# A change to a kernel

A Trainium2 kernel in raw Bass. Each change is traced through the code before it is run; then its result is given, and at the end why.

## The inputs

From the reference program:

~~~python
D_MODEL = 1024
BATCH = 1
SEQ = 256
DEPTH = 2
CHUNK = 64
HEAD_DIM = 64
D_POOL = D_MODEL // 4
POOL_WINDOWS = (2, 4, 8, 16)
N_POOL_GROUPS = len(POOL_WINDOWS)
POOL_GROUP = D_POOL // N_POOL_GROUPS
D_CHUNK = 3 * D_MODEL // 8
N_CHUNK_HEADS = D_CHUNK // HEAD_DIM
LEFT_CHUNKS = 8
BAND = (LEFT_CHUNKS + 1) * CHUNK
REL_CLIP = 128
D_SB = D_MODEL - D_POOL - D_CHUNK
N_SB_HEADS = D_SB // HEAD_DIM
SB_BLOCK = 128
D_IN = D_POOL + 3 * D_CHUNK + 3 * D_SB
D_FF = ((8 * D_MODEL // 3 + 127) // 128) * 128
N_EXPERTS = 8
TOP_K = 2
D_FF_EXPERT = D_FF
N_DENSE = (DEPTH + 1) // 2
N_MOE = DEPTH // 2
ALPHA = (2.0 * DEPTH) ** 0.25
BETA = (8.0 * DEPTH) ** -0.25
LN_EPS = 1e-5
RMS_EPS = 1e-6
NEG_INF = -1e30
GRID_W = 64
BLOCK = 128
NA_HEADS = 8
NA_ROW_K = 8
NA_COL_K = 16
SW_Q_HEADS = 8
SW_KV_HEADS = 2
SW_WINDOW = 128
DIFF_HEADS = 4
N_BRANCH = 3
BRANCH_W = 512
D_FF_2 = 2816
ROPE_THETA = 10000.0
EPS = 1e-6
NEG = -1e30
A_W = NA_HEADS * HEAD_DIM
B_QW = SW_Q_HEADS * HEAD_DIM
def setup_inputs(seed=0):
    out = dict(first_inputs(seed))
    for name, value in second_inputs(seed + 1).items():
        if name != "x":
            out[name + "_2"] = value
    return out
def setup_inputs(seed=0):
    import zlib
    import numpy as np
    out = dict(_drawn_inputs(seed))
    spreads = {}
    factors = {'pool_scale': 3.155, 'sw_sink_2': 8.0, 'diff_lambda_k1_2': 4.998, 'ffn2_post_g_2': 2.706}
    for name, (base, spread) in spreads.items():
        noise = np.random.default_rng([zlib.crc32(name.encode()), seed]).standard_normal(out[name].shape)
        drawn = base * np.exp(spread * noise) if base else spread * noise
        out[name] = __import__('jax').numpy.asarray(drawn.astype(out[name].dtype))
    for name, factor in factors.items():
        out[name] = (out[name] * factor).astype(out[name].dtype)
    return out
~~~

## The kernel

This version passes the check below. Parts that the changes do not touch are left out, as marked.

~~~python
import math
from contextlib import ExitStack
import numpy as np
import concourse.bass as bass
from concourse import mybir
F32 = mybir.dt.float32
F32R = mybir.dt.float32r
I32 = mybir.dt.int32
U32 = mybir.dt.uint32
BF16 = mybir.dt.bfloat16
ALU = mybir.AluOpType
ACT = mybir.ActivationFunctionType
AX_X = mybir.AxisListType.X
P = 128
D = 1024
S = 256
TT = S // P
KD = D // P
HD = 64
N_LAYERS = 2
FF = 2816
FCH = 256
N_FCH = FF // FCH
N_EXPERTS = 8
# ... lines 25 to 32 left out
D_IN = 2560
# ... lines 34 to 38 left out
RMS_EPS = 1e-6
# ... lines 40 to 97 left out
    earlier = np.broadcast_to(np.tril(np.ones((8, 8)), -1).reshape(1, 64), (P, 64))
    return {"c_slots": slots.astype(np.float32), "c_tokens": np.ascontiguousarray(tokens, dtype=np.float32), "c_masks": masks, "c_causal": causal, "c_rope": rope, "c_pool": pool.astype(np.float32),
            "c_ident": np.eye(P, dtype=np.float32), "c_earlier": np.ascontiguousarray(earlier, dtype=np.float32)}
class Chunk:
    def __init__(self, half, rest):
        self.half, self.rest = half, rest
    def at(self, base):
        return self.half * 2 + (self.rest + base)
    def turns(self, first):
        return self.half + (self.rest // 2 + first)
    def next(self, n=1):
        return Chunk(self.half, self.rest + n)
# ... lines 110 to 115 left out
def program(nc, a, out):
    with ExitStack() as ctx:
        def sb(name, shape, dt=F32):
            return ctx.enter_context(nc.sbuf_tensor(name, shape, dt))
        def sem(name):
            return ctx.enter_context(nc.semaphore(name))
# ... lines 122 to 130 left out
        rows = sb("rows", [P, TT, D_IN])
        raw_a = sb("raw_a", [P, 2, 4096])
        hi_a = sb("hi_a", [P, 2, 4096], F32R)
        lo_a = sb("lo_a", [P, 2, 4096], F32R)
        with nc.sbuf_tensor("mixb", [P, TT, 3072], F32) as mixb:
            pass
        with nc.sbuf_tensor("lo_b", [P, 2, 2048], F32R) as lo_b:
            pass
# ... lines 139 to 146 stand in the diff
        vec = sb("vec", [P, 2, D])
        qkT = sb("qkT", [P, 2, 512])
        with nc.sbuf_tensor("raw_c", [P, 2048], F32) as raw_c:
            pass
        sc = sb("sc", [P, 2, TT, S])
        pT = sb("pT", [P, 2, TT, S])
        bias = sb("bias", [P, 2, TT, S])
        mask = sb("mask", [P, TT, S])
        ident = sb("ident", [P, P])
        rope = sb("rope", [P, 2, TT, HD])
        pre_g = sb("pre_g", [P, 3 * N_LAYERS * KD])
        stat = sb("stat", [P, 256])
        earlier = sb("earlier", [P, 64])
# ... lines 160 to 166 left out
        ss = stat[:, 0:8]
# ... lines 168 to 172 left out
        pre_rstd = stat[:, 152:154]
# ... lines 174 to 177 left out
        esink = stat[:, 48:56].rearrange("p (s t) -> p s t", t=TT)
        rsum = stat[:, 56:64].rearrange("p (s t) -> p s t", t=TT)
        logit = stat[:, 64:80].rearrange("p (t e) -> p t e", t=TT)
        top = stat[:, 80:82]
        rank = stat[:, 208:224].rearrange("p (t e) -> p t e", t=TT)
        gates = stat[:, 104:120].rearrange("p (t e) -> p t e", t=TT)
        gsum = stat[:, 120:122]
# ... lines 185 to 190 stand in the diff
        slot_of = stat[:, 176:192].rearrange("p (t e) -> p t e", t=TT)
        most = stat[:, 192:193]
# ... lines 193 to 195 left out
        before_op = bias[:, 0, 0, P:2 * P]
        any_op = bias[:, 0, 1, 0:P]
# ... lines 198 to 203 stand in the diff
        def places(which):
            return tp[:, which // 2, 8 * which:8 * which + 8]
        def pick(odd):
            return (hT_hi, hT_lo)[odd][:, 2, :]
        def put(odd):
            return (hT_hi, hT_lo)[odd][:, 3, :]
        acc = ctx.enter_context(nc.psum_tensor("acc", [P, 4, 512], F32))
        pp = ctx.enter_context(nc.psum_tensor("pp", [P, TT, 512], F32))
        tp = ctx.enter_context(nc.psum_tensor("tp", [P, 2, 512], F32))
# ... lines 213 to 236 left out
        s_blo = sem("s_blo")
        s_bused = sem("s_bused")
# ... lines 239 to 244 stand in the diff
        s_gained = sem("s_gained")
        s_thi = sem("s_thi")
        s_tlo = sem("s_tlo")
# ... lines 248 to 254 left out
        s_pre = sem("s_pre")
# ... lines 256 to 333 left out
        block = ctx.enter_context(nc.Block())
# ... lines 335 to 505 left out
        def _(pe):
# ... lines 507 to 536 left out
                    turn_tile(0, src, n["rows"] + 1, n["g"], n["lo"])
# ... lines 538 to 557 left out
            def products(out_ap, ks, ts, wh, wl):
                ks = list(ks)
                if n["fresh"]:
# ... lines 561 to 571 left out
                    ks = ks[4:]
# ... lines 573 to 588 left out
            def wait_pp():
                if n["ppa"]:
                    pe.wait_ge(s_ppa, n["ppa"])
                if n["ppv"]:
                    pe.wait_ge(s_ppv, n["ppv"])
            def turn_ahead(g, lo):
                turn_tile(0, x, n["rows"] + 1, g, lo)
                n["ahead"] = 1
            def project_out(width, chunks):
                pe.wait_ge(s_accfree, n["acc"]) if n["acc"] else None
                for j in range(chunks):
                    slot = take_a()
                    wh = hi_a[:, slot, 0:KD * width].rearrange("p (k n) -> p k n", k=KD)
                    wl = lo_a[:, slot, 0:KD * width].rearrange("p (k n) -> p k n", k=KD)
                    for tt in range(TT):
                        wait_tile(tt)
                        for h in range(width // 512):
                            cs = slice(h * 512, (h + 1) * 512)
                            ks, ts = list(range(KD)), slice(tt * P, (tt + 1) * P)
                            if tt == 1 and j + 1 == chunks:
# ... lines 609 to 611 left out
                                ks = ks[6:]
# ... lines 613 to 629 left out
            def gather(e, count):
                turn_pick(e, count)
                one_hot, bank = pick(e.odd), 2 * e.odd
                for k in range(KD):
                    ks = slice(k * P, (k + 1) * P)
# ... lines 635 to 643 left out
            def scatter(tt, bank, odd, halves=(0, 1)):
                lhs = put(odd)[:, tt * P:(tt + 1) * P]
                for h in halves:
                    cs = slice(512 * h, 512 * (h + 1))
                    for part, src in enumerate((y_hi, y_lo)):
# ... lines 649 to 657 stand in the diff
                    wl = lo_a[:, slot, :].rearrange("p (g k n) -> p g k n", g=2, k=KD)
                    pe.wait_ge(s_ahi, a0 + 1)
                    wait_pp()
                    for h in range(2):
                        pe.wait_ge((s_ghifront, s_ghi)[h], 1)
                        for k in range(4 * h, 4 * h + 4):
                            nc.tensor.matmul(pp[:, 0, :], uT_hi[:, k, 0:P], wh[:, :, k, :], start=(k == 0), stop=False,
                                             skip_group_check=True)
                    for h in range(2):
                        pe.wait_ge((s_glofront, s_glo)[h], 1)
                        for k in range(4 * h, 4 * h + 4):
                            nc.tensor.matmul(pp[:, 0, :], uT_lo[:, k, 0:P], wh[:, :, k, :], start=False, stop=False,
                                             skip_group_check=True)
# ... lines 671 to 674 left out
                    mm.then_inc(s_pp, TT)
                def gate_up(c, e, j):
                    if sparse and isinstance(j, int) and j == 0 and is_first(e):
# ... lines 678 to 680 left out
                    pe.wait_ge(s_alo, c.at(a0 + 1))
                    opening = experts == 1 and isinstance(j, int) and j == 1
                    if c.rest == 0:
# ... lines 684 to 696 stand in the diff
                                      lambda k: wh[:, :, k, :], lambda k: wl[:, :, k, :])
                        mm.then_inc(s_pp, TT // tiles)
                def turn(c):
                    bank = (g0 + c.rest) % 2
                    pe.wait_ge(s_ppv, c.half * 4 + (2 * c.rest + 2 + ppv0))
                    pe.wait_ge(s_tlo, c.at(lo0 - 1))
# ... lines 703 to 709 stand in the diff
                    pe.wait_ge(s_blo, c.at(b0 + 1))
                    pe.wait_ge(s_tlo, c.at(lo0 + 1))
                def part(c, kk, tt, e, j, halves=(0, 1)):
                    slot = (b0 - 1 + c.rest) % 2
                    first = isinstance(j, int) and j == 0 and kk == 0 and (sparse or is_first(e))
                    last = isinstance(j, int) and j == N_FCH - 1 and kk == 1 and (sparse or experts == 1 or is_last(e))
                    bank = 2 * e.odd if sparse else 2 * tt
                    hb = hi_c if slot and not sparse or is_last_rows(e, j) and sparse else hi_b
                    k, ts = (slot, slice(kk * P, (kk + 1) * P)) if sparse else (2 * slot + kk,
                                                                                slice(tt * P, (tt + 1) * P))
                    for h in halves:
                        cs = slice(kk * 1024 + h * 512, kk * 1024 + (h + 1) * 512)
                        mm = split3(acc[:, bank + h, :], hT_hi[:, k, ts], hT_lo[:, k, ts], hb[:, cs],
                                    lo_b[:, slot, cs], first, last)
                    return mm
# ... lines 725 to 730 left out
                def head():
                    gate_up(Chunk(0, 0), Expert(0, 0), 0)
                    if experts > 1:
                        turn(Chunk(0, 0))
                def side_b(c, e, j):
                    if not sparse and isinstance(j, int) and j == 0 and is_first(e):
# ... lines 737 to 746 stand in the diff
                        part(c, 0, 0, e, j)
                        turn(c.next())
# ... lines 749 to 754 stand in the diff
                    if j == 1 and not is_last(e):
                        turn_pick(Expert(None, 1 - e.odd), e.index + 2)
# ... lines 757 to 765 left out
                def tail(c, e, j):
# ... lines 767 to 782 left out
                    for tt in range(TT):
                        if experts == 1 and tt == 1:
                            part(Chunk(c.half, c.rest - 1), 1, 1, e, j - 1).then_inc(s_bused, 1)
                        for h in range(2):
# ... lines 787 to 806 stand in the diff
                maps = MAPS[kind]
                items = maps // 2 if kind == "diff" else maps
                per = maps // items
                vw = 128 if kind == "diff" else HD
                m0, i0, tq0 = n["map"], n["item"], n["qkT"]
# ... lines 812 to 821 left out
                def qk(m):
                    M = m0 + m
# ... lines 824 to 914 left out
            slot = [0]
# ... lines 916 to 921 stand in the diff
                    for _ in range(count):
# ... lines 923 to 929 left out
                        if what == "out":
                            bank, ks, cs = half, range(4), slice(512 * half, 512 * half + 512)
                            pe.wait_ge(s_tlo, turned[tt])
                        else:
                            bank, ks, cs = tt, range(4 * half, 4 * half + 4), slice(0, width)
                            wait_tile(tt)
                        if (what == "out" or half == 0) and fill_free[bank] is not None:
                            pe.wait_ge(*fill_free[bank])
                        depth = 4 if what == "out" else KD
                        wh = hi_a[:, slot[0], 0:depth * width].rearrange("p (k n) -> p k n", k=depth)
                        wl = lo_a[:, slot[0], 0:depth * width].rearrange("p (k n) -> p k n", k=depth)
# ... lines 941 to 960 left out
                def turn(src, c0, tt):
                    n["lo"] += 1
                    group([(kk * P, src[:, tt, c0 + kk * P:c0 + (kk + 1) * P]) for kk in range(4)],
                          (s_tlo, n["lo"]), 0)
                    n["g"] += 1
                    turned[tt] = n["lo"]
# ... lines 967 to 1104 left out
                def turn(tt, k0, bank):
                    n["rows"] += 1
                    n["lo"] += 1
                    n["g"] += 1
                    turned[tt, k0] = n["lo"]
                    pe.wait_ge(s_rows, n["rows"])
                    src = [t[:, tt, (k0 + kk) * P:(k0 + kk + 1) * P] for kk in range(4)]
                    if bank is not None:
                        group([(kk * P, src[kk]) for kk in range(4)], (s_tlo, n["lo"]), bank)
                        return
                    pe.wait_ge(*fill_free[0])
                    for kk in range(4):
                        mm = nc.tensor.transpose(pp[:, 0, kk * P:(kk + 1) * P], src[kk], ident[:, :])
                    mm.then_inc(s_tps, 1)
                    fill_free[0] = (s_tlo, n["lo"])
# ... lines 1120 to 1254 left out
            for i in range(N_LAYERS):
                transpose_rows(x, at=6, idle=0 if i else 8)
                first_mixer(i)
                transpose_rows(x, at=KD if i else 6, idle=16 if i else 4)
# ... lines 1259 to 1261 left out
                else:
                    ffn(1)
            for l in range(N_LAYERS):
# ... lines 1265 to 1275 stand in the diff
            landed = [-16, -16]
            n["b"], n["bu"] = 1, 2
            landed_b = [0, 0]
            def hi_chunk_a(freed=None):
# ... lines 1280 to 1284 left out
                nc.scalar.activation(hi_a[:, slot, :], raw_a[:, slot, :], ACT.Copy).then_inc(s_ahi, 1)
                n["a"] += 1
            def hi_tile(tt, gained=False):
                for g in range(2):
# ... lines 1289 to 1293 left out
                    else:
                        act.wait_ge(s_tps, n["g"])
                        src = tp[:, (n["g"] - 1) % 2, :]
                    nc.scalar.activation(uT_hi[:, 4 * g:4 * g + 4, tt * P:(tt + 1) * P],
                                         src.rearrange("p (k s) -> p k s", k=4), ACT.Copy).then_inc(s_thi, 1)
            def hi_turned(tt):
                n["g"] += 1
                act.wait_ge(s_tps, n["g"])
                nc.scalar.activation(hT_hi[:, :, tt * P:(tt + 1) * P], tp[:, 0, :].rearrange("p (k s) -> p k s", k=4),
                                     ACT.Copy).then_inc(s_thi, 1)
# ... lines 1304 to 1329 left out
            def gathered_opening():
# ... lines 1331 to 1335 left out
                nc.scalar.activation(put(0), pp[:, 1, 0:S], ACT.Copy)
            def split_y(odd):
                nc.scalar.activation(y_hi[:, :].rearrange("p (h c) -> p h c", h=2), acc[:, 2 * odd:2 * odd + 2, :],
                                     ACT.Copy).then_inc(s_yhi, 1)
            def split_y_half(odd, h):
                nc.scalar.activation(y_hi[:, 512 * h:512 * h + 512], acc[:, 2 * odd + h, :], ACT.Copy) \
                  .then_inc(s_yhi, 1)
# ... lines 1343 to 1348 stand in the diff
                    if final and isinstance(c.half, int) and c.at(0) >= last - 1:
                        return
                    slot = (a1 + c.rest) % 2
                    if part == 0:
                        act.wait_ge(s_al[slot], c.turns(0) * 32 + (base[slot] + 32))
# ... lines 1354 to 1371 stand in the diff
                        act.wait_ge(s_bl[slot], c.turns(0) * 16 + (base_b[slot] + 16))
                    else:
                        act.wait_ge(s_blast, 16)
                    nc.scalar.activation(dst[:, :], raw_b[:, slot, :] if src is None else src, ACT.Copy) \
                      .then_inc(s_bhi, 1)
                def last_rows(c):
                    act.wait_ge(s_bused, c.at(bu0 - 1))
                    hi_rows(c, hi_c if (b0 - 1 + c.rest) % 2 else hi_b)
                def down_side(c, src=None):
                    slot = (b0 - 1 + c.rest) % 2
                    hi_hidden(c)
                    act.wait_ge(s_bused, c.at(bu0 if sparse else bu0 - 1))
                    hi_rows(c, hi_c if slot and not sparse else hi_b, src)
                def head():
                    if sparse:
                        nc.scalar.activation(stat[:, 146:147], zcol, ACT.Silu)
                    if scaled:
                        n["pre"] += 1
                        act.wait_ge(s_pre, n["pre"])
                    body(Chunk(0, 0), Expert(0, 0), None)
                def body(c, e, j):
# ... lines 1393 to 1405 left out
                    if experts == 1 and isinstance(j, int) and j == N_FCH - 1:
# ... lines 1407 to 1409 left out
                        hi_hidden(c)
# ... lines 1411 to 1416 stand in the diff
                    if sparse and isinstance(j, int) and j == 0:
                        act.wait_ge(s_bused, c.at(bu0))
                        split_y(1 - e.odd)
                    if sparse and isinstance(j, int) and j == 4 and not is_last(e):
# ... lines 1421 to 1432 left out
                        landed_b[(b0 - 1 + c) % 2] += 16
# ... lines 1434 to 1441 stand in the diff
                    for d in src.shape[1:]:
# ... lines 1443 to 1449 left out
                    if n["ss"]:
                        act.wait_ge(s_ss, n["ss"])
# ... lines 1452 to 1454 left out
            def soft_exp(m, kind):
                M = n["m0"] + m
# ... lines 1457 to 1471 left out
            def sb_sigmoids(m):
                M = n["m0"] + m
# ... lines 1474 to 1477 left out
            def attend(kind, between, behind, item, turned=None):
# ... lines 1479 to 1482 left out
                def pair():
                    n["g"] += 1
                    act.wait_ge(s_tps, n["g"])
                    nc.scalar.activation(qkT[:, n["qkT"] % 2, :], tp[:, 0, :], ACT.Copy).then_inc(s_qkT, 1)
# ... lines 1487 to 1774 left out
        def _(dve):
            n = Tally()
            def link(ins):
                n["dve"] += 1
                ins.then_inc(s_dve, 1)
                dve.wait_ge(s_dve, n["dve"])
# ... lines 1781 to 1797 left out
            def lo_tile(tt, gained=False):
                for g in range(2):
# ... lines 1800 to 1803 left out
                    ks, ts = slice(4 * g, 4 * g + 4), slice(tt * P, (tt + 1) * P)
# ... lines 1805 to 1814 left out
            def lo_halves(size=4096, parts=(0, 1)):
# ... lines 1816 to 1819 left out
                for part in parts:
                    dve.wait_ge(*((s_ahalf, n["half"]), (s_ahi, n["a"]))[part])
                    cs = slice(part * size // 2, (part + 1) * size // 2)
                    ins = nc.vector.tensor_tensor(lo_a[:, slot, cs], raw_a[:, slot, cs],
                                                  hi_a[:, slot, cs].bitcast(F32), ALU.subtract)
                    if part:
                        ins.then_inc(s_alo, 1)
# ... lines 1827 to 1834 left out
            def wait_pre():
                n["pre"] += 1
                dve.wait_ge(s_pre, n["pre"])
            def write_pick(e, count):
                for tt in range(TT):
                    ins = nc.vector.tensor_scalar(pick(e.odd)[:, tt * P:(tt + 1) * P], slot_ids,
                                                  slot_of[:, tt, bass.ds(count, 1)], None, ALU.is_equal)
                ins.then_inc(s_pick, 1)
# ... lines 1843 to 1862 left out
            def split_y(odd, count):
                dve.wait_ge(s_yhi, count)
                nc.vector.tensor_tensor(y_lo[:, :].rearrange("p (h c) -> p h c", h=2), acc[:, 2 * odd:2 * odd + 2, :],
                                        y_hi[:, :].rearrange("p (h c) -> p h c", h=2).bitcast(F32),
                                        ALU.subtract).then_inc(s_ylo, 1)
            def split_y_half(odd, count, h):
                dve.wait_ge(s_yhi, count)
                cs = slice(512 * h, 512 * h + 512)
                nc.vector.tensor_tensor(y_lo[:, cs], acc[:, 2 * odd + h, :], y_hi[:, cs].bitcast(F32), ALU.subtract) \
                  .then_inc(s_ylo, 1)
            def merge(tt, bank, e):
                dve.wait_ge(s_merged, e * 2 + 1)
                o = merged[:, tt, :].rearrange("p (h c) -> p h c", h=2)
                nc.vector.scalar_tensor_tensor(out=o, in0=acc[:, bank:bank + 2, :],
                                               scalar=gates[:, tt, bass.ds(e, 1)], in1=o, op0=ALU.mult,
# ... lines 1878 to 1886 stand in the diff
                def lo_next(c, part):
                    if final and isinstance(c.half, int) and c.at(0) >= N_FCH - 2:
                        return
                    slot = (a1 + c.rest) % 2
                    dve.wait_ge((s_ahalf, s_ahi)[part], c.at((half0, a1)[part] + 1))
                    cs = slice(part * 2048, (part + 1) * 2048)
                    ins = nc.vector.tensor_tensor(lo_a[:, slot, cs], raw_a[:, slot, cs],
# ... lines 1894 to 1907 stand in the diff
                                                                 scalar=gates[:, tt, bass.ds(e.index, 1)],
                                                                 in1=u, op0=ALU.mult, op1=ALU.mult)
                        ins.then_inc(s_ppv, TT // tiles)
# ... lines 1911 to 1919 stand in the diff
                    dve.wait_ge(s_bhi, c.at(b0 + 1))
# ... lines 1921 to 1923 left out
                    if own:
                        dve.wait_ge(s_bused, c.at(bu0 - 1))
                        src = raw_c[:, :]
                    nc.vector.tensor_tensor(lo_b[:, slot, :], src, hb[:, :].bitcast(F32),
                                            ALU.subtract).then_inc(s_blo, 1)
# ... lines 1929 to 1981 left out
                n["a"] += k
# ... lines 1983 to 1989 stand in the diff
                return rest
            def norm_sum(tt, sparse=False, factor=ALPHA):
                bank = 2 - 2 * tt if sparse else 2 * tt
                for h in range(2):
                    dve.wait_ge((s_accfront, s_acc)[h][tt], n["acc"])
                    o, y = x[:, tt, 512 * h:512 * h + 512], acc[:, bank + h, :]
                    total = (sm, smb)[h][:, tt:tt + 1]
                    if sparse:
                        ins = nc.vector.scalar_tensor_tensor(out=o, in0=y, scalar=gates[:, tt, N_EXPERTS - 1:N_EXPERTS],
                                                             in1=o, op0=ALU.mult, op1=ALU.add, accum_out=total)
                    else:
                        ins = nc.vector.scalar_tensor_tensor(out=o, in0=o, scalar=factor, in1=y, op0=ALU.mult,
                                                             op1=ALU.add, accum_out=total)
                link(ins)
                nc.vector.tensor_scalar(nmean[:, tt:tt + 1], sm[:, tt:tt + 1], smb[:, tt:tt + 1], -1.0 / D * D ** -0.5,
                                        ALU.add, ALU.mult).then_inc(s_nmean, 1)
# ... lines 2006 to 2044 left out
            def post_front(tt, slot):
                for h in range(2):
# ... lines 2047 to 2049 left out
                    ins = nc.vector.tensor_tensor(merged[:, tt, cs], acc[:, 2 * tt + h, :], vec[:, slot, cs], ALU.mult)
# ... lines 2051 to 2074 left out
            def attend(kind, dst, ahead, item, done=None, opening=None, early=None):
# ... lines 2076 to 2080 left out
                def scores(m):
                    M = m0 + m
# ... lines 2083 to 2121 left out
                def stick(m):
                    M = m0 + m
# ... lines 2124 to 2134 left out
                def combine(it):
                    M = m0 + 2 * it
# ... lines 2137 to 2151 left out
                def output(it):
                    I, M = i0 + it, m0 + it
# ... lines 2154 to 2405 left out
                def turn(which):
                    dve.wait_ge(s_fea, evicted[which][0])
                    dve.wait_ge(s_fev, evicted[which][1])
                    rotate(projected(which)[1], 2 if which == "kb" else 8, which == "qb")
# ... lines 2410 to 2619 left out
        def _(g):
            n = Tally()
            def link(ins):
                n["pool"] += 1
                ins.then_inc(s_pool, 1)
                g.wait_ge(s_pool, n["pool"])
# ... lines 2626 to 2634 left out
            def root(count, c0, c1, eps, signalled):
                n["ss"] += count
                if count:
                    g.wait_ge(s_ss, n["ss"])
                dst = pre_rstd if signalled is s_pre else rstd[:, c0:c1]
                link(nc.gpsimd.tensor_scalar(ss[:, c0:c1], ss[:, c0:c1], eps, None, ALU.add))
                nc.gpsimd.tensor_tensor(dst, ss[:, c0:c1], half_pow[:, c0:c1], ALU.pow).then_inc(signalled, 1)
# ... lines 2642 to 2674 left out
            def layer_norm():
                for tt in range(TT):
# ... lines 2677 to 2693 stand in the diff
                    g.dma_start(x_rows[tt * P:(tt + 1) * P, :], x[:, tt, :]).then_inc(s_xstored, 16)
                g.wait_ge(s_xstored, 16 * TT)
                for e in range(1, N_EXPERTS):
# ... lines 2697 to 2699 left out
                    g.indirect_dma_start(out=picked[:, :], out_offset=None, in_=x_rows,
                                         in_offset=bass.IndirectOffsetOnAxis(ap=token_at[:, 0:1], axis=0),
                                         bounds_check=S - 1, oob_is_err=False).then_inc(s_picked, 16)
# ... lines 2703 to 2709 left out
            def rotate(c0):
                for tt in range(TT):
                    v = mixb[:, tt, c0:c0 + 512].rearrange("p (h d) -> p h d", d=HD)
                    w = t[:, tt, 0:512].rearrange("p (h d) -> p h d", d=HD)
                    for half in range(2):
                        o = slice(32 * half, 32 * half + 32)
                        i_ = slice(32 - 32 * half, 64 - 32 * half)
                        ins = nc.gpsimd.tensor_tensor(w[:, :, o], v[:, :, i_],
# ... lines 2718 to 2734 left out
            for i in range(N_LAYERS):
# ... lines 2736 to 2754 left out
                    nc.gpsimd.memset(merged[:, :, :], 0.0).then_inc(s_merged, 1)
                layer_norm()
# ... lines 2757 to 2763 stand in the diff
                g.dma_start(sink[:, :], row_bcast(a["sw_sink_2"][l])).then_inc(s_lam, 16)
                load_mask(2)
# ... lines 2766 to 2779 left out
                store_bias(NA_HEADS - 1)
                for slot in range(2):
# ... lines 2782 to 2788 stand in the diff
                     .then_inc(s_biasl[slot], 16)
# ... lines 2790 to 2804 left out
                root(0, 0, 6, RMS_EPS / (1.0 - lam_init) ** 2, s_rstd)
                n["sum"] += 1
                g.wait_ge(s_sum, n["sum"])
                root(0, 6, 8, RMS_EPS / (1.0 - lam_init) ** 2, s_rstd)
# ... lines 2809 to 2818 stand in the diff
def by_chunk(w, widths):
    *lead, rows, _ = w.shape
    v = np.moveaxis(w.reshape(*lead, rows // P, P, -1), -3, -2)
    parts = np.split(v, np.cumsum(widths)[:-1], axis=-1)
    return np.ascontiguousarray(np.concatenate([p.reshape(*lead, P, -1) for p in parts], axis=-1))
def gate_and_up(gate, up):
# ... lines 2825 to 2834 left out
def laid_out(inputs):
    w = {k: np.asarray(v) for k, v in inputs.items()}
    out = {name: np.ascontiguousarray(w[name]) for name in NAMES}
    pre = np.stack([w["ffn1_pre_g_2"], w["mix_pre_g_2"], w["ffn2_pre_g_2"]], axis=1)
# ... lines 2839 to 2871 left out
~~~

## The check

Each version is built for the chip and then run in the instruction-level simulator with its race detector on. The run must end, and the outputs must be finite and agree with the reference within bounds. A version can fail by a data race, a semaphore race, a deadlock, NaN or inf, wrong values, a read of memory that it has not written, or a refusal by the build. The simulator fills memory that was never written with NaN and refuses most reads of bytes that still belong to an earlier tile.

## Change 1, to the kernel above

~~~diff
--- before.py
+++ after.py
@@ -139,8 +139,8 @@
         raw_b = sb("raw_b", [P, 2, 2048])
         hi_b = sb("hi_b", [P, 2048], F32R)
         x = sb("x", [P, TT, D])
-        uT_hi = sb("uT_hi", [P, KD, S], F32R)
-        uT_lo = sb("uT_lo", [P, KD, S], F32R)
+        uT = sb("uT", [P, 2, KD, S], F32R)
+        uT_hi, uT_lo = uT[:, 0, :, :], uT[:, 1, :, :]
         hT_hi = sb("hT_hi", [P, 4, S], F32R)
         hT_lo = sb("hT_lo", [P, 4, S], F32R)
         merged = sb("merged", [P, TT, D])
@@ -185,6 +185,7 @@
         lam_s = stat[:, 124:126]
         lam_e = stat[:, 126:128]
         nlam = stat[:, 128:129]
+        post_eps = stat[:, 224:226]
         nsink = stat[:, 136:144]
         zcol = stat[:, 144:145]
         chosen = stat[:, 160:176].rearrange("p (t e) -> p t e", t=TT)
@@ -198,6 +199,9 @@
         token_ids = bias[:, 1, 0, :]
         token_sum = stat[:, 194:195]
         hi_c = x_hi[:, :, :].rearrange("p t d -> p (t d)")
+        by_token = qkT[:, 0, 0:S]
+        def block_bank(block, g):
+            return (pp[:, 1 - g, :] if block else tp[:, g, :])
         def centred(tt):
             return rows[:, 0, 512 + D * tt:512 + D * (tt + 1)]
         sums = rows[0:64, :, 0:512]
@@ -239,6 +243,12 @@
         s_pp = sem("s_pp")
         s_ppa = sem("s_ppa")
         s_ppv = sem("s_ppv")
+        s_gate = sem("s_gate")
+        s_low = sem("s_low")
+        s_gsum = sem("s_gsum")
+        s_graw = sem("s_graw")
+        s_upsum = sem("s_upsum")
+        s_bytoken = sem("s_bytoken")
         s_acc = [sem("s_acc0"), sem("s_acc1")]
         s_accfree = sem("s_accfree")
         s_tps = sem("s_tps")
@@ -649,9 +659,36 @@
                         mm = nc.tensor.matmul(acc[:, bank + h, :], lhs, src[:, cs], start=(part == 0),
                                               stop=(part == 1), skip_group_check=True)
                 return mm
-            def ffn(experts, sparse=False, ahead=False):
+            def ffn(experts, sparse=False, ahead=False, scaled=False):
                 a0, b0, g0, lo0, ppv0 = n["a"], n["b"], n["g"], n["lo"], n["ppv"]
                 tiles = 1 if sparse else TT
+                dense = experts == 1
+                turns = 1 + scaled if dense else experts * N_FCH
+                if scaled:
+                    n["pre"] += 1
+                def turn_factors():
+                    pe.wait_ge(s_pre, n["pre"])
+                    for tt in range(TT):
+                        mm = nc.tensor.transpose(pp[:, 0, tt * P:(tt + 1) * P],
+                                                 pre_rstd[:, tt:tt + 1].to_broadcast([P, P]), ident[:, :])
+                    mm.then_inc(s_tps, 1)
+                def gate_up_blocks(slot, opening):
+                    wh = hi_a[:, slot, :].rearrange("p (g k n) -> p g k n", g=2, k=KD)
+                    wl = lo_a[:, slot, :].rearrange("p (g k n) -> p g k n", g=2, k=KD)
+                    for block in range(2):
+                        if opening and block == 1:
+                            turn(Chunk(0, 0))
+                        ws = slice(block * P, (block + 1) * P)
+                        for g in range(2):
+                            if opening and block and g:
+                                pe.wait_ge(s_tlo, lo0 + 1)
+                            bank = block_bank(block, g)
+                            for k in range(KD):
+                                nc.tensor.matmul(bank.rearrange("p (c s) -> p c s", c=2), wh[:, g, k, ws], uT[:, :, k, :],
+                                                 start=(k == 0), stop=False, skip_group_check=True)
+                                mm = nc.tensor.matmul(bank[:, 0:S], wl[:, g, k, ws], uT_hi[:, k, :], start=False,
+                                                      stop=(k == KD - 1), skip_group_check=True)
+                            mm.then_inc((s_gate, s_pp)[g], 1)
                 def gate_up_gathered():
                     slot = a0 % 2
                     wh = hi_a[:, slot, :].rearrange("p (g k n) -> p g k n", g=2, k=KD)
@@ -684,13 +721,16 @@
                         wait_pp()
                     else:
                         pe.wait_ge(s_ppv, c.half * 4 + (2 * c.rest - opening + ppv0))
+                    if dense and not (isinstance(j, int) and j == 0):
+                        if opening and scaled:
+                            turn_factors()
+                        gate_up_blocks(slot, opening)
+                        return
                     if sparse and isinstance(j, int) and j == 0:
                         pe.wait_ge(s_glo, e.index + 1)
                     wh = hi_a[:, slot, :].rearrange("p (g k n) -> p g k n", g=2, k=KD)
                     wl = lo_a[:, slot, :].rearrange("p (g k n) -> p g k n", g=2, k=KD)
                     for tt in range(tiles):
-                        if opening and tt == 1:
-                            turn(Chunk(c.half, c.rest - 1))
                         wait_tile(tt)
                         tile = e.odd if sparse else tt
                         mm = products(pp[:, tt, :], range(KD), slice(tile * P, (tile + 1) * P),
@@ -703,7 +743,7 @@
                     for kk in range(2):
                         for tt in range(tiles):
                             at = (kk * tiles + tt) * P
-                            mm = nc.tensor.transpose(tp[:, bank, at:at + P],
+                            mm = nc.tensor.transpose((pp[:, 0, :] if dense else tp[:, bank, :])[:, at:at + P],
                                                      rows[:, tt, FCH + kk * P:FCH + (kk + 1) * P], ident[:, :])
                     mm.then_inc(s_tps, 1)
                 def enter(c):
@@ -737,10 +777,8 @@
                         pe.wait_ge(s_accfree, n["acc"])
                     if experts == 1 and isinstance(j, int) and j == N_FCH - 2:
                         enter(c)
-                        part(c, 0, 0, e, j)
-                        turn(c.next())
-                        part(c, 0, 1, e, j)
-                        part(c, 1, 0, e, j)
+                        for kk, tt in ((0, 0), (0, 1), (1, 0)):
+                            part(c, kk, tt, e, j)
                         return
                     if sparse and is_last(e) and isinstance(j, int) and j == N_FCH - 2:
                         enter(c)
@@ -749,6 +787,8 @@
                         part(c, 1, 0, e, j).then_inc(s_bused, 1)
                         return
                     down(c, e, j).then_inc(s_bused, 1)
+                    if dense:
+                        return
                     turn(c.next())
                     if not sparse or not isinstance(j, int):
                         return
@@ -787,20 +827,20 @@
                             part(c, 0, tt, e, j, (h,))
                             if ahead and tt == 1 and h == 1:
                                 bank_free[0] = bank_free[1] = (s_tlo, lo0 + experts * N_FCH)
-                                turn_ahead(g0 + experts * N_FCH, lo0 + experts * N_FCH)
+                                turn_ahead(g0 + turns, lo0 + experts * N_FCH)
                             part(c, 1, tt, e, j, (h,)).then_inc((s_accfront, s_acc)[h][tt], 1)
                 ffn_walk(pe, experts, gate_up, side_b, head, tail)
                 k = experts * N_FCH
                 n["a"] += k
                 n["b"] += k
-                n["g"] += k
+                n["g"] += turns
                 n["lo"] += k
                 n["pp"] += 2 * k
                 n["ppa"] += 2 * k
                 n["ppv"] += 2 * k
                 if not ahead:
                     bank_free[0] = bank_free[1] = (s_tlo, n["lo"])
-                pp_free[:] = [(s_ppv, n["ppv"] - 1), (s_ppv, n["ppv"])]
+                pp_free[:] = [(s_ppv, n["ppv"] - (not dense)), (s_ppv, n["ppv"])]
                 n["acc"] += 1
             def attend(kind, src, between, behind, item):
                 q0, k0, v0 = MIX_AT[kind]
@@ -916,6 +956,7 @@
             fill_free = [None, None]
             def mixer():
                 n["unit"] = 0
+                n["pre"] += 1
                 fill_free[:] = pp_free
                 turned, evicted = {}, {}
                 def units(count):
@@ -1265,11 +1306,11 @@
                 if l == 0:
                     spin(40, pp[:, 1, 0:P])
                 transpose_rows(x, at=7 if l else 6, idle=0 if l else 8)
-                ffn(1, ahead=True)
+                ffn(1, ahead=True, scaled=True)
                 transpose_rows(x, at=7)
                 mixer()
                 transpose_rows(x, at=7)
-                ffn(1, ahead=l + 1 < N_LAYERS)
+                ffn(1, ahead=l + 1 < N_LAYERS, scaled=True)
         @block.scalar
         def _(act):
             n = Tally()
@@ -1343,6 +1384,8 @@
             def ffn(experts, final=False, sparse=False, scaled=False):
                 a1, b0, g0, pp0, bu0 = n["a"], n["b"], n["g"], n["pp"], n["bu"]
                 tiles = 1 if sparse else TT
+                dense, gate0 = experts == 1, n["gate"]
+                turns = 1 + scaled if dense else experts * N_FCH
                 last = experts * N_FCH - 1
                 base, base_b = list(landed), list(landed_b)
                 def hi_next(c, part):
@@ -1354,18 +1397,42 @@
                     cs = slice(part * 2048, (part + 1) * 2048)
                     nc.scalar.activation(hi_a[:, slot, cs], raw_a[:, slot, cs], ACT.Copy) \
                       .then_inc((s_ahalf, s_ahi)[part], 1)
+                def is_opening(c):
+                    return isinstance(c.half, int) and c.at(0) == 0
+                def low_part(c, block, g):
+                    if g:
+                        act.wait_ge(s_pp, c.half * 4 + (2 * c.rest + block + 1 + pp0))
+                    else:
+                        act.wait_ge(s_gate, c.half * 4 + (2 * c.rest + block - 1 + gate0))
+                    nc.scalar.activation(rows[:, block, (2 + g) * FCH:(3 + g) * FCH], block_bank(block, g)[:, S:2 * S],
+                                         ACT.Copy).then_inc(s_low, 1)
                 def silu(c, which=range(tiles)):
                     for tt in which:
+                        if dense and not is_opening(c):
+                            low_part(c, tt, 0)
+                            act.wait_ge(s_gsum, c.half * 4 + (2 * c.rest + tt - 1 + gate0))
+                            nc.scalar.activation(rows[:, tt, 0:FCH], rows[:, tt, 0:FCH], ACT.Silu).then_inc(s_ppa, 1)
+                            low_part(c, tt, 1)
+                            continue
                         act.wait_ge(s_pp, c.half * 4 + (2 * c.rest + tt + 1 + TT - tiles + pp0))
                         nc.scalar.activation(rows[:, tt, 0:FCH], pp[:, tt, 0:FCH], ACT.Silu,
                                              scale=pre_rstd[:, tt:tt + 1] if scaled else 1.0) \
                           .then_inc(s_ppa, TT // tiles)
                 def hi_hidden(c):
                     slot = (b0 - 1 + c.rest) % 2
-                    act.wait_ge(s_tps, c.at(g0 + 1))
+                    if dense and not is_opening(c):
+                        act.wait_ge(s_ppv, c.half * 4 + (2 * c.rest + 2 + pp0))
+                        nc.scalar.activation(hT_hi[:, 2 * slot:2 * slot + 2, :], rows[:, :, FCH:2 * FCH], ACT.Copy) \
+                          .then_inc(s_thi, 1)
+                        return
+                    act.wait_ge(s_tps, c.at(g0 + turns if dense else g0 + 1))
                     ks = slice(slot, slot + 1) if sparse else slice(2 * slot, 2 * slot + 2)
                     nc.scalar.activation(hT_hi[:, ks, :].rearrange("p k s -> p (k s)"),
-                                         tp[:, (g0 + c.rest) % 2, 0:tiles * S], ACT.Copy).then_inc(s_thi, 1)
+                                         (pp[:, 0, :] if dense else tp[:, (g0 + c.rest) % 2, :])[:, 0:tiles * S],
+                                         ACT.Copy).then_inc(s_thi, 1)
+                def factors():
+                    act.wait_ge(s_tps, g0 + 1)
+                    nc.scalar.activation(by_token, pp[:, 0, 0:S], ACT.Copy).then_inc(s_bytoken, 1)
                 def hi_rows(c, dst, src=None):
                     slot = (b0 - 1 + c.rest) % 2
                     if src is None:
@@ -1411,6 +1478,8 @@
                         hi_next(c, 0)
                     else:
                         silu(c)
+                        if scaled and is_opening(c):
+                            factors()
                         hi_next(c, 0)
                         down_side(c, raw_c[:, :] if is_last_rows(e, j) else None)
                     hi_next(c, 1)
@@ -1434,8 +1503,10 @@
                 n["bu"] += k - 1
                 n["a"] += k
                 n["b"] += k
-                n["g"] += k
+                n["g"] += turns
                 n["pp"] += 2 * k
+                if dense:
+                    n["gate"] += 2 * (k - 1)
             def squares(srcs, unused=None):
                 for src, col, b, scale in srcs:
                     w = 1
@@ -1878,9 +1949,16 @@
                                                op1=ALU.add).then_inc(s_merged, 1)
             def ffn(experts, final=False, sparse=False, scaled=False):
                 a1, b0, g0, hi0, ppa0, half0 = n["a"], n["b"], n["g"], n["thi"], n["ppa"], n["half"]
+                low0, graw0 = n["low"], n["graw"]
                 bu0 = n["bu"] + 2
                 tiles = 1 if sparse else TT
+                dense = experts == 1
+                turns = 1 + scaled if dense else experts * N_FCH
                 left = []
+                if scaled:
+                    n["bytoken"] += 1
+                def is_opening(c):
+                    return isinstance(c.half, int) and c.at(0) == 0
                 def rest():
                     for c, part in left:
                         lo_next(c, part)
@@ -1894,14 +1972,30 @@
                                                   hi_a[:, slot, cs].bitcast(F32), ALU.subtract)
                     if part:
                         ins.then_inc(s_alo, 1)
+                def block_sums(c, block):
+                    gate, low_gate, low_up = (rows[:, block, k * FCH:(k + 1) * FCH] for k in (0, 2, 3))
+                    dve.wait_ge(s_low, c.half * 8 + (4 * c.rest + 2 * block - 3 + low0))
+                    ins = nc.vector.tensor_tensor(gate, block_bank(block, 0)[:, 0:S], low_gate, ALU.add)
+                    if scaled:
+                        ins.then_inc(s_graw, 1)
+                        if isinstance(c.half, int) and c.at(0) == 1 and block == 0:
+                            dve.wait_ge(s_bytoken, n["bytoken"])
+                        dve.wait_ge(s_graw, c.half * 4 + (2 * c.rest + block - 1 + graw0))
+                        ins = nc.vector.tensor_tensor(gate, gate, by_token, ALU.mult)
+                    ins.then_inc(s_gsum, 1)
+                    dve.wait_ge(s_low, c.half * 8 + (4 * c.rest + 2 * block - 2 + low0))
+                    nc.vector.tensor_tensor(low_up, block_bank(block, 1)[:, 0:S], low_up, ALU.add).then_inc(s_upsum, 1)
+                    dve.wait_ge(s_upsum, c.half * 4 + (2 * c.rest + block - 1 + low0 // 2))
+                    dve.wait_ge(s_ppa, c.half * 4 + (2 * c.rest + block + 1 + ppa0))
+                    nc.vector.tensor_tensor(rows[:, block, FCH:2 * FCH], gate, low_up, ALU.mult).then_inc(s_ppv, 1)
                 def hidden(c, e, which=range(tiles)):
                     for tt in which:
+                        if dense and not is_opening(c):
+                            block_sums(c, tt)
+                            continue
                         dve.wait_ge(s_ppa, c.half * 4 + (2 * c.rest + tt + 1 + TT - tiles + ppa0))
                         o, s, u = rows[:, tt, FCH:2 * FCH], rows[:, tt, 0:FCH], pp[:, tt, FCH:2 * FCH]
-                        if scaled:
-                            ins = nc.vector.scalar_tensor_tensor(out=o, in0=s, scalar=pre_rstd[:, tt:tt + 1], in1=u,
-                                                                 op0=ALU.mult, op1=ALU.mult)
-                        elif experts == 1 or sparse:
+                        if experts == 1 or sparse:
                             ins = nc.vector.tensor_tensor(o, s, u, ALU.mult)
                         else:
                             ins = nc.vector.scalar_tensor_tensor(out=o, in0=s,
@@ -1911,9 +2005,14 @@
                 def turned(c):
                     slot = (b0 + c.rest) % 2
                     dve.wait_ge(s_thi, c.at(hi0 + 1))
+                    if dense and not is_opening(c):
+                        ks = slice(2 * slot, 2 * slot + 2)
+                        nc.vector.tensor_tensor(hT_lo[:, ks, :], rows[:, :, FCH:2 * FCH], hT_hi[:, ks, :].bitcast(F32),
+                                                ALU.subtract).then_inc(s_tlo, 1)
+                        return
                     ks = slice(slot, slot + 1) if sparse else slice(2 * slot, 2 * slot + 2)
                     nc.vector.tensor_tensor(hT_lo[:, ks, :].rearrange("p k s -> p (k s)"),
-                                            tp[:, (g0 + c.rest) % 2, 0:tiles * S],
+                                            (pp[:, 0, :] if dense else tp[:, (g0 + c.rest) % 2, :])[:, 0:tiles * S],
                                             hT_hi[:, ks, :].rearrange("p k s -> p (k s)").bitcast(F32),
                                             ALU.subtract).then_inc(s_tlo, 1)
                 def lo_b_rows(c, spare=False, own=False):
@@ -1983,7 +2082,11 @@
                 n["half"] += k
                 n["b"] += k
                 n["bu"] += k - 1
-                n["g"] += k
+                n["g"] += turns
+                if dense:
+                    n["low"] += 4 * (k - 1)
+                if scaled:
+                    n["graw"] += 2 * (k - 1)
                 n["thi"] += k
                 n["pp"] += 2 * k
                 n["ppa"] += 2 * k
@@ -2677,17 +2780,20 @@
                     root(1, 6 + tt, 7 + tt, LN_EPS, s_rstd)
                 load_gain()
                 load_gain()
-            def post_norm(factor):
+            def post_norm(factor, unscaled=False):
                 for tt in range(TT):
                     n["ss"] += 2
                     g.wait_ge(s_ss, n["ss"])
                     link(nc.gpsimd.tensor_scalar(ss[:, tt:tt + 1], ss[:, tt:tt + 1], ssb[:, tt:tt + 1],
-                                                 RMS_EPS / factor ** 2, ALU.add, ALU.add))
+                                                 post_eps[:, tt:tt + 1] if unscaled else RMS_EPS / factor ** 2,
+                                                 ALU.add, ALU.add))
                     nc.gpsimd.tensor_tensor(rstd[:, tt:tt + 1], ss[:, tt:tt + 1], half_pow[:, tt:tt + 1], ALU.pow) \
                       .then_inc(s_rstd, 1)
                 load_gain()
-            def pre_norm():
+            def pre_norm(factor=None):
                 root(2, 2, 4, RMS_EPS, s_pre)
+                if factor:
+                    link(nc.gpsimd.tensor_scalar(post_eps, ss[:, 2:4], RMS_EPS / factor ** 2, None, ALU.mult))
             def rows_of_experts():
                 for tt in range(TT):
                     g.wait_ge(s_xhi, tt + 1)
@@ -2757,7 +2863,7 @@
                 if i == 1:
                     rows_of_experts()
                 layer_norm()
-            pre_norm()
+            pre_norm(0.5)
             for l in range(N_LAYERS):
                 for k, name in enumerate(("q1", "k1", "q2", "k2")):
                     g.dma_start(lam4[:, k, :], row_bcast(a["diff_lambda_%s_2" % name][l])).then_inc(s_lam, 16)
@@ -2782,7 +2888,7 @@
                     n["nb_st%d" % slot] += 16
                     g.wait_ge(s_nbst[slot], n["nb_st%d" % slot])
                 load_mask(3)
-                post_norm(0.5)
+                post_norm(0.5, True)
                 pre_norm()
                 def load_na(h, slot):
                     g.dma_start(bias[:, slot, :, :], na_bias[h].rearrange("(t p) k -> p t k", p=P)) \
@@ -2809,10 +2915,10 @@
                 load_gain()
                 load_gain()
                 post_norm(0.5)
-                pre_norm()
-                post_norm(0.5)
+                pre_norm(0.5)
+                post_norm(0.5, True)
                 if l + 1 < N_LAYERS:
-                    pre_norm()
+                    pre_norm(0.5)
 NAMES = ["x", "pool_w", "pool_scale", "g_mix", "ln1_g", "ln1_b", "ln2_g", "ln2_b", "moe_router",
          "ffn1_post_g_2", "sw_sink_2", "diff_lambda_q1_2", "diff_lambda_k1_2",
          "diff_lambda_q2_2", "diff_lambda_k2_2", "diff_subln_g_2", "b_gate_2", "mix_post_g_2", "ffn2_post_g_2"]
~~~

### Trace

1. Hunks in order.
 - uT_hi and uT_lo become halves of one `uT`.
 - `post_eps = stat[:, 224:226]`; `by_token = qkT[:, 0, 0:S]`; `block_bank` (block 0: tp[0], tp[1]; block 1: pp[1], pp[0]).
 - Six semaphores: s_gate, s_low, s_gsum, s_graw, s_upsum, s_bytoken.
 - PE: `turn_factors` writes pp[0]; `gate_up_blocks` serves dense chunks from 1 on; the dense `turn` writes pp[0] and runs for chunk 0 only; the counts of g, pre and pp_free change.
 - ACT: `low_part`, a new silu path, a new `hi_hidden`, and `factors` reading pp[0].
 - DVE: `block_sums`, a direct `turned`, no pre_rstd factor in `hidden`.
 - Pool: post_eps written in `pre_norm`, read in `post_norm`.

2. Is the arithmetic preserved? `wh[:, g, k, ws]` is 128 columns, and the moving operand `uT[:, :, k, :]` is 2×256 = 512, one bank. Columns 0:256 get wh·hi + wl·hi, and 256:512 get wh·lo. `start=(k == 0)` on the 512-wide matmul clears the bank's bits, and the 256-wide one then adds. The Trainium skill's PSUM page gives the clear as the whole 2 KiB bank, so this is sound. The result already has hidden rows on partitions, so dropping the transposes is consistent.

3. The up branch loses rstd. `silu(rstd*g)*u` makes the output larger by 1/rstd per token. The post norm then needs eps/rstd², and `ss[:, 2:4]` after root's in-place eps add is 1/rstd². `post_eps = ss * RMS_EPS / factor**2` matches. `pre_norm(0.5)` precedes each of the two scaled FFNs of a layer, and `post_norm(0.5, True)` follows each. The values hold.

4. post_eps is read from ss after s_pre was signalled. Could ss[:, 2:4] be rewritten first? The next squares of x need the post-normed x, so they need s_rstd, which Pool issues after `link` has waited for the post_eps write. That order closes it. Whether stat 224:226 has another name in the omitted lines is not visible.

5. Counts, with bases 0 and chunk 1 (rest=1).
 - s_gate: block 0 waits 2+0-1 = 1, block 1 waits 2.
 - s_pp: chunk 0 gave 2; the up banks give 3 and 4, and ACT waits 2+0+1 = 3, then 4.
 - s_low: DVE waits 4-3 = 1, 2, 3, 4, the order of `low_part`.
 - s_upsum is two per chunk, base low0//2.
 Chunk 10 ends at s_gate 20 and s_low 40, as the tallies 2*(k-1) and 4*(k-1) say. In the loop, half adds 4, and 8 for s_low, which is two chunks. All agree.

6. Do ACT and DVE collide in a bank? ACT reads columns S:2S and increments s_low; DVE waits for that s_low before reading 0:S. The next `low_part` read is of another bank. For chunk c from 2 on PE waits `2*c.rest + ppv0`, all blocks of c-1, before overwriting. These reads are ordered.

7. Is an hT slot overwritten while PE reads it? `hi_hidden(c)` now waits s_ppv of chunk c, which follows PE's gate_up(c). The walker is left out; if gate_up(c) is issued after side_b(c-2), as head and side_b suggest, then matmuls completing in program order cover the slot.

8. The opening is chunk 1, scaled, with ppv0 = lo0 = g0 = 0. PE waits s_ppv >= 2*1-1 = 1, so pp[0] of chunk 0 has been consumed. `turn_factors` waits s_pre, writes `pp[:, 0, 0:256]`, and raises s_tps to 1. The input is rstd broadcast along the free dimension, so its transpose holds rstd by token on every partition. The values are right.

9. Block 0 then runs 32 matmuls into tp[0] and tp[1]. At block 1, `turn(Chunk(0, 0))` waits `s_ppv >= 2`, then `s_tlo >= -1`, and transposes rows into pp[0], 512 columns wide. Its reader afterwards, `turned`, is covered: `if opening and block and g: pe.wait_ge(s_tlo, lo0 + 1)` stands before block 1's up product into pp[0].

10. Who else reads pp[0] between the two PE writes? ACT's `factors`: `act.wait_ge(s_tps, g0 + 1)`, then a Copy of `pp[:, 0, 0:S]` into by_token, raising s_bytoken. Does anything make `turn` follow that copy? The candidate is s_ppv = 2. It comes from DVE's `hidden` of tile 1, which waits s_ppa = 2 from ACT's second Silu. But ACT's body is `silu(c)` and then `if scaled and is_opening(c): factors()`. The copy follows that Silu, so s_ppv = 2 says nothing about it.

11. Other candidates. The s_alo wait for chunk 1 stands before `turn_factors`, so it cannot cover a copy that waits on that turn's s_tps. s_bytoken is waited on only by DVE, in `block_sums` of chunk 1, whose first s_ppv increment is 3. PE asks only for 2. Inside `gate_up_blocks` block 0 has no wait, and both waits of `turn` are printed. PE never waits on s_bytoken or on anything later on ACT before it rewrites pp[0].

12. Does the distance of 32 matmuls order it? It gives several microseconds, so the copy will normally be finished, but no semaphore says so. TensorE's write and ScalarE's read lie in the same bank, partitions and columns. The skill's PSUM page requires a semaphore guard by bank and quadrant. If ACT is late, by_token would take transposed hidden values. The finding stands, in every scaled FFN.

13. Remaining places. No wait cycle appears: factors needs s_tps 1, which needs s_ppv 1 from the earlier Silu; hi_hidden needs s_tps 2, issued after block 0. The reuse of qkT as by_token lies outside the mixer. `hi_hidden` uses the pp0 tally for s_ppv; whether the omitted code keeps the two totals equal is not shown. Each DVE sum takes one PSUM input and one from SBUF, which is legal.

14. Weighing: arithmetic, counts and operands hold as printed. The one fault is the unordered pair on pp[:, 0], ACT's factors copy against PE's opening transpose. A detector that follows semaphore order should report it at the first scaled FFN; only one that judges by actual times would let it through. The forecast is a data race.

Verdict before the run: it fails with a data race (chance of passing: 27 in 100).

### Result

The version failed with a data race.

~~~text
PsumBankConflict: PSUM bank conflict (core 0): PE WRITE(pp) and the earlier Activation READ(pp) both use PSUM bank 4, partitions 0-31, and nothing orders them: the earlier instruction is Activation instruction #762 and engine PE is only synchronized with Activation instructions through #761.
Prior Instruction I-15462 : ACT Activation wait:S[s_tps]>=130 out=[dt.float32@qkT_set:[[1024, 128], [1, 256]]] in=[dt.float32@pp_set:[[1024, 128], [1, 256]], 0, 1, 0] func=ActivationFunctionType.Copy  update:S[s_bytoken]++1
Current Instruction I-7866 :  PE Matmult wait:S[s_tlo]>=126 out=[dt.float32@pp_set:[[1024, 128], [1, 128]]] in=[dt.float32@ident_set:[[128, 128], [1, 128]], dt.float32@rows_set+256:[[5120, 128], [1, 128]]] start_tensor_calc=True stop_tensor_calc=True is_transpose=True tile_size=(128, 128) tile_position=(0, 0) 
~~~

## Trying a fix

Steps 10 and 11 found it. The Activation read waiting for s_tps >= 130 and raising s_bytoken is the copy in `factors`; the PE write waiting for s_tlo >= 126 is a transpose of `turn(Chunk(0, 0))`. PE reaches only Activation #761, not #762. PE must await that s_bytoken increment before `turn`.

~~~diff
--- before.py
+++ after.py
@@ -667,4 +667,5 @@
                 if scaled:
                     n["pre"] += 1
+                    n["bytoken"] += 1
                 def turn_factors():
                     pe.wait_ge(s_pre, n["pre"])
@@ -678,4 +679,6 @@
                     for block in range(2):
                         if opening and block == 1:
+                            if scaled:
+                                pe.wait_ge(s_bytoken, n["bytoken"])
                             turn(Chunk(0, 0))
                         ws = slice(block * P, (block + 1) * P)
~~~

Each scaled FFN raises s_bytoken once, and the PE tally now advances once with it, so the wait places the copy before the transposes into pp[0]. No cycle arises: the copy needs only `turn_factors`, issued earlier on PE, and the Activation work before it. The unscaled FFN skips the wait. The remaining risk is a second fault later on, likely in the left-out walker or in `hi_hidden`, which bases its s_ppv wait on pp0. Chance of passing: 77 in 100.

The patched version passed the check.

The patched version passed, in the simulator only and not run on a chip. The patch cures the fault: PE's rewrite of pp[0] now follows the copy's completion. It gives up only the freedom of that `turn` to start before the copy ends, and block 0 still runs ahead of the wait. The unscaled FFN has no such copy and needs no wait. The second fault that the forecast guessed at in left-out lines did not show.

## Why change 1 failed

The deciding rule is in the Trainium skill's PSUM page: a TensorE write and a ScalarE read of one bank and quadrant need a semaphore between them. Before the change, `turn` wrote a tp bank and no `factors` copy read pp[0], so the s_ppv waits covered the reads of pp[0], and `turn` waited on s_tlo for its tp bank. On a chip, the 32 matmuls of block 0 make an overlap unlikely, but a late ACT would collide or copy the wrong values; not run.

The trace in hindsight. The forecast of a data race was right. Steps 10 and 11 decided it, and both hold.

Recounted against the code: 32 matmuls in block 0; s_ppv waits of 1 and 2 with base 0; s_gate ending at 20 and s_low at 40.

Step 7 rests on the left-out walker, and steps 4 and 13 leave unseen aliases and tallies open. Step 3's reading of ss as 1/rstd² also needs `half_pow`, whose value is not printed. The patched version keeps all of these parts and passes, so nothing in them fails the check in the simulator. Step 14's remark about a detector that judges by actual times was not run.

To carry over. When a change gives a PSUM bank an extra short-lived use, check that the next writer is ordered after that use's reader, by a semaphore which the reader raises or through a chain of waits that starts at the reader or at work ordered after it. A count raised by earlier work on the reader's engine does not cover the read.
